# A change to a kernel

A Trainium2 kernel in raw Bass. Each change is traced through the code before it is run; then its result is given, and at the end why.

## The inputs

From the reference program:

~~~python
D_MODEL = 1024
BATCH = 1
SEQ = 512
DEPTH = 2
CHUNK = 64
GDN_HEADS = 8
GDN_DK = 128
GDN_DV = 128
GDN_CONV = 4
GDN_QK = GDN_HEADS * GDN_DK
GDN_V = GDN_HEADS * GDN_DV
GDN_IN = 2 * GDN_QK + 2 * GDN_V + 2 * GDN_HEADS
GDN_DT_MIN = 1e-3
GDN_DT_MAX = 1e-1
S5_GROUP = 16
S5_GROUPS = D_MODEL // S5_GROUP
S5_STATE = 64
S5_DT_MIN = 1e-3
S5_DT_MAX = 1e-1
D_FF = 11 * D_MODEL // 4
N_EXPERTS = 8
TOP_K = 2
D_FF_EXPERT = D_FF // 2
N_EVEN = (DEPTH + 1) // 2
N_ODD = DEPTH // 2
ALPHA = (2 * DEPTH) ** 0.25
BETA_INIT = (8 * DEPTH) ** -0.25
LN_EPS = 1e-5
NORM_EPS = 1e-6
HEAD_DIM = 64
A_HEADS = 6
A_NOPE = 64
A_ROPE = 32
A_V = 64
Q_LORA = 768
KV_LORA = 256
ROPE_THETA = 10000.0
B_HEADS = 6
DILATED_PATTERNS = ((128, 1), (512, 4), (2048, 16))
C_HEADS = 4
IDX_HEADS = 8
IDX_DIM = 64
TOPK_MAX = 256
Q_BLOCK = 128
A_WIDTH = A_HEADS * A_V
B_WIDTH = B_HEADS * HEAD_DIM
C_WIDTH = C_HEADS * HEAD_DIM
MIX_WIDTH = A_WIDTH + B_WIDTH + C_WIDTH
N_ALIBI = B_HEADS + C_HEADS
def setup_inputs(seed=0):
    out = dict(first_inputs(seed))
    for name, value in second_inputs(seed + 1).items():
        if name != "x":
            out[name + "_2"] = value
    return out
def setup_inputs(seed=0):
    import zlib
    import numpy as np
    out = dict(_drawn_inputs(seed))
    spreads = {}
    factors = {'gdn_norm_g': 6.693,
     's5_lam_re': 8.0,
     's5_lam_im': 3.652,
     's5_log_dt': 3.563,
     's5_b_re': 4.418,
     's5_b_im': 4.339,
     's5_c_re': 4.316,
     's5_c_im': 4.614,
     'moe_b_router': 8.0,
     'b_ada_2': 6.07,
     'q_norm_g_2': 8.0,
     'kv_norm_g_2': 8.0,
     'w_uk_2': 2.756}
    for name, (base, spread) in spreads.items():
        noise = np.random.default_rng([zlib.crc32(name.encode()), seed]).standard_normal(out[name].shape)
        drawn = base * np.exp(spread * noise) if base else spread * noise
        out[name] = jnp.asarray(drawn.astype(out[name].dtype))
    for name, factor in factors.items():
        out[name] = (out[name] * factor).astype(out[name].dtype)
    return out
~~~

## The kernel

This version passes the check below. Parts that the changes do not touch are left out, as marked.

~~~python
from contextlib import ExitStack
import numpy as np
import concourse.bass as bass
from concourse import mybir
F32 = mybir.dt.float32
F32R = mybir.dt.float32r
ALU = mybir.AluOpType
ACT = mybir.ActivationFunctionType
AX_X = mybir.AxisListType.X
P = 128
D = 1024
KD = D // P
S = 512
# ... lines 14 to 26 left out
FT = FF_PART // P
# ... lines 28 to 30 left out
RING_COLS = 2080
UP_COLS = 256
class Weights:
# ... lines 34 to 42 left out
        for src in sources:
# ... lines 44 to 46 left out
    def view(self, index, lo=False):
        src, slot, _ = self.tiles[index]
        k, n = src.shape[1], src.shape[2]
        return (self.ring_r if lo else self.ring)[:, slot, 0:k * n].rearrange("p (k n) -> p k n", n=n)
    def flat(self, stage, i):
        src, slot, _ = self.tiles[self.first[stage] + i]
        return [r[:, slot, 0:src.shape[1] * src.shape[2]] for r in (self.ring, self.ring_r)]
    def arrived(self, eng, stage, i):
        _, slot, ready = self.tiles[self.first[stage] + i]
# ... lines 56 to 63 left out
    def load(self, sp, index):
        src, slot, _ = self.tiles[index]
        sp.dma_start(self.view(index), src).then_inc(self.loaded[slot], 16)
# ... lines 67 to 82 left out
class Program:
    def __init__(self, nc, ctx):
        self.nc, self.ctx = nc, ctx
        self.sets = [[ctx.enter_context(nc.semaphore(f"{w}_{i}")) for i in range(56)] for w in ("even", "odd")]
        self.turn, self.dirty = 0, []
    def sbuf(self, name, shape, ctx=None):
# ... lines 89 to 91 left out
        self.prog, self.name = prog, name
        self.loads, self.after = None, None
# ... lines 94 to 101 left out
    def counter(self, name):
        self.taken.append(self.free.pop(0))
        return self.taken[-1]
# ... lines 105 to 111 left out
        def _(sp):
            for s in self.prog.dirty:
                sp.sem_clear(s)
            if self.loads:
                self.loads(sp)
            self.prog.weights.fill(sp, self.name)
        self.block_ctx.__exit__(None, None, None)
        self.prog.dirty, self.prog.turn = self.taken, 1 - self.prog.turn
# ... lines 120 to 148 left out
        x, _ = W.flat(self.name, j)
# ... lines 150 to 152 left out
        for cs, _ in self.pieces(j):
# ... lines 154 to 179 left out
def hi_slots(prog, own, name):
    return own.enter_context(prog.nc.sbuf_tensor(name, [P, 2, RING_COLS], F32R))[:, :, :]
def load_meanwhile(st, pairs):
    landed = st.counter("landed")
    @st.sync
    def _(sp):
        for dst, src in pairs:
            sp.dma_start(dst, src).then_inc(landed, 16)
        sp.wait_ge(landed, 16 * len(pairs))
def project(prog, name, srcs, groups, hi=None, meanwhile=()):
# ... lines 190 to 196 left out
        _, _, width, tok, rows, _, _ = groups[i]
# ... lines 198 to 251 left out
        def _(act):
            def copy_out(i, g):
                if by_act[i]:
                    act.wait_ge(product, i + 1)
                    nc.scalar.activation(g[5], result(i), g[6] or ACT.Copy).then_inc(act_copied, 1)
            in_turn(lambda j: tiles.split_hi(act, j), copy_out)
        @st.vector
        def _(dve):
            def copy_out(i, g):
                if not by_act[i]:
                    dve.wait_ge(product, i + 1)
                    nc.vector.tensor_copy(g[5], result(i)).then_inc(dve_copied, 1)
            in_turn(lambda j: tiles.split_lo(dve, j), copy_out)
def turn_split(prog, name, jobs, meanwhile=()):
# ... lines 266 to 271 left out
        def _(pe):
            for i, (sources, _, _) in enumerate(jobs):
                if i >= 8:
                    pe.wait_ge(lo_done, i - 7)
                for j, s in enumerate(sources):
                    m = nc.tensor.transpose(ps[:, i % 8, j * P:(j + 1) * P], s, prog.ident)
                m.then_inc(turned, 1)
        @st.scalar
        def _(act):
            for i, (_, hi, _) in enumerate(jobs):
                act.wait_ge(turned, i + 1)
                nc.scalar.activation(hi, ps[:, i % 8, :], ACT.Copy).then_inc(hi_done, 1)
        @st.vector
        def _(dve):
            for i, (_, hi, lo) in enumerate(jobs):
                dve.wait_ge(hi_done, i + 1)
                nc.vector.tensor_tensor(lo, ps[:, i % 8, :], hi.bitcast(F32), ALU.subtract).then_inc(lo_done, 1)
def transpose_stage(prog, name, jobs, pool_side=None):
# ... lines 290 to 297 left out
        def _(pe):
            for i, (sources, _) in enumerate(jobs):
                if i >= 8:
                    pe.wait_ge((act_copied, dve_copied)[i % 2], (i - 8) // 2 + 1)
                for j, s in enumerate(sources):
                    m = nc.tensor.transpose(ps[:, i % 8, j * P:(j + 1) * P], s, ident)
                m.then_inc(turned, 1)
# ... lines 305 to 309 left out
        def _(act):
            for i in range(0, len(jobs), 2):
                act.wait_ge(turned, i + 1)
                nc.scalar.activation(jobs[i][1], fit(jobs[i][1], out(i)), ACT.Copy).then_inc(act_copied, 1)
        @st.vector
        def _(dve):
            for i in range(1, len(jobs), 2):
                dve.wait_ge(turned, i + 1)
                nc.vector.tensor_copy(jobs[i][1], fit(jobs[i][1], out(i))).then_inc(dve_copied, 1)
# ... lines 319 to 321 left out
def out_norm(prog, name, gb_src, gate=None, feature=None, last=False, split=True):
# ... lines 323 to 332 left out
    with ExitStack() as own:
# ... lines 334 to 338 left out
        with Stage(prog, name) as st:
            turned, x_hi_done, x_lo_done = st.counter("turned"), st.counter("x_hi_done"), st.counter("x_lo_done")
            product, gated, added = st.counter("product"), st.counter("gated"), st.counter("added")
            landed, dve_link, var_ready = st.counter("landed"), st.counter("dve_link"), st.counter("var_ready")
# ... lines 343 to 347 left out
            def _(sp):
                sp.dma_start(gb[:, :, :], gb_src).then_inc(landed, 16)
                if last:
                    W.fill(sp, name)
                    for t in range(NT):
                        sp.wait_ge(normed, t + 1)
                        sp.dma_start(prog.out[t * P:(t + 1) * P, :], x_tok[:, t, :]).then_inc(stored, 16)
                    sp.wait_ge(stored, 16 * NT)
# ... lines 356 to 435 left out
            def _(dve):
# ... lines 437 to 496 left out
                dve.wait_ge(landed, 16)
# ... lines 498 to 508 left out
def layer_norm(prog, name, gb_src, last=False, split=True, meanwhile=()):
    nc, ps, acc, x_tok = prog.nc, prog.ps, prog.acc, prog.x_tok
    with ExitStack() as own:
# ... lines 512 to 517 left out
        with Stage(prog, name) as st:
            landed, loaded = st.counter("landed"), st.counter("loaded")
# ... lines 520 to 524 left out
            def _(sp):
                sp.dma_start(gb[:, :, :], gb_src).then_inc(landed, 16)
                for dst, src in meanwhile:
                    sp.dma_start(dst, src).then_inc(loaded, 16)
# ... lines 529 to 549 left out
            def _(dve):
# ... lines 551 to 557 left out
                def centre(t):
                    if t == 0:
                        dve.wait_ge(landed, 16)
# ... lines 561 to 578 left out
            def _(act):
                for t in range(NT):
                    act.wait_ge(var_ready, t + 1)
                    nc.scalar.activation(sd[:, t:t + 1], var[:, t:t + 1], ACT.Sqrt).then_inc(sd_ready, 1)
                if not last:
                    for t in range(NT):
                        for h in range(2) if split else (0,):
                            act.wait_ge(turned, 2 * t + h + 1)
                            nc.scalar.activation(dst(prog.x_hi if split else prog.x_feat, t, h), bank(t, h), ACT.Copy
                                                 ).then_inc(act_copied, 1)
            @st.tensor
            def _(pe):
                if not last:
                    for t in range(NT):
                        pe.wait_ge(done, t + 1)
                        for k in range(KD):
                            m = nc.tensor.transpose(ps[:, 2 * t + k // 4, (k % 4) * P:(k % 4 + 1) * P],
                                                    x_tok[:, t, k * P:(k + 1) * P], prog.ident)
                            if k % 4 == 3:
                                m.then_inc(turned, 1)
# ... lines 599 to 611 left out
            def _(pool):
                nc.gpsimd.memset(padded[:, :, 0:PAD], 0.0).then_inc(zeroed, 1)
                for f in range(NQK):
                    pool.wait_ge(activated, f + 1)
                    if f >= 2:
                        pool.wait_ge(summed, f - 1)
                    nc.gpsimd.tensor_tensor(sq[:, f % 2, :], dests[f], dests[f], ALU.mult).then_inc(squared, 1)
# ... lines 619 to 683 left out
    (g, beta, G, beG, kd, eL, t0, t1, ln_rk, G_less, beta_rk, eps_q) = tabs
# ... lines 685 to 828 left out
        def _(act):
            for i in range(HG):
                act.wait_ge(shifted, i + 1)
                nc.scalar.activation(dec[:, i, :], dec[:, i, :], ACT.Exp).then_inc(decayed, 1)
                if i >= 2:
                    act.wait_ge(scaled, i - 1)
                nc.scalar.activation(eg[:, i % 2, :], ps[:, 4 * (i % 2), :], ACT.Exp).then_inc(grown, 1)
        @st.gpsimd
        def _(pool):
            for i in range(HG):
                d = dec[:, i, :].rearrange("p (c n) -> p c n", n=P)
                pool.wait_ge(decayed, i + 1)
                nc.gpsimd.tensor_tensor(d, d, prog.tri.unsqueeze(1).to_broadcast([P, NCH, P]), ALU.mult
                                        ).then_inc(masked, 1)
                pool.wait_ge(grown, i + 1)
                pool.wait_ge(product, 3 * i + 3)
                nc.gpsimd.tensor_tensor(q[:, h0 + i, :], q[:, h0 + i, :], eg[:, i % 2, :], ALU.mult
                                        ).then_inc(scaled, 1)
# ... lines 847 to 864 left out
        def _(pool):
            for n in range(N):
                level, i = divmod(n, HG)
                if n >= 2:
                    pool.wait_ge(u_ready, n - 1)
                nc.gpsimd.tensor_tensor(blocks(part[:, n % 2, :]), blocks(am[:, i, 0:W]),
                                        prog.level_masks[:, level, :].unsqueeze(1).to_broadcast([P, NCH, HB]),
                                        ALU.mult).then_inc(cut, 1)
                if n == 1:
                    nc.gpsimd.memset(inv_t[:, :, :], 0.0).then_inc(cleared, 1)
# ... lines 875 to 962 left out
        def _(dve):
            for c in range(NCH):
                nc.vector.tensor_tensor(heads(vb[:, c, :]), heads(v_tok[:, c, hs]),
                                        beta[:, c, h0:h0 + HG].unsqueeze(2).to_broadcast([P, HG, P]),
                                        ALU.mult).then_inc(vb_ready, 1)
            for c in range(NCH):
                dve.wait_ge(u_ready, c + 1)
                nc.vector.tensor_copy(u[:, c, :], ps[:, c, :]).then_inc(u_copied, 1)
        @st.gpsimd
        def _(pool):
            for c in range(NCH):
                nc.gpsimd.tensor_tensor(heads(kb[:, c, :]), heads(k_tok[:, c, hs]),
                                        beG[:, c, h0:h0 + HG].unsqueeze(2).to_broadcast([P, HG, P]),
                                        ALU.mult).then_inc(kb_ready, 1)
            pool.wait_ge(kb_ready, NCH)
            for c in range(NCH):
                nc.gpsimd.tensor_tensor(heads(k_tok[:, c, hs]), heads(k_tok[:, c, hs]),
                                        kd[:, c, h0:h0 + HG].unsqueeze(2).to_broadcast([P, HG, P]), ALU.mult)
# ... lines 981 to 997 left out
        def _(act):
            for i in range(HG):
                act.wait_ge(w_ready, i + 1)
                nc.scalar.activation(w_t[:, i, :], ps[:, 4 + i, :], ACT.Copy).then_inc(w_copied, 1)
# ... lines 1002 to 1097 left out
        def new(name, shape, c=own):
            return prog.sbuf(name, shape, c)
# ... lines 1100 to 1103 left out
        g, beta, _, beG, kd, eL, _, _, ln_rk, G_less, beta_rk, eps_q = tabs
# ... lines 1105 to 1108 left out
        prog.level_masks = masks[:, :].rearrange("p (l n) -> p l n", n=HB)
# ... lines 1110 to 1144 left out
GROUPS, GC, GP = 64, 16, 64
PAIRS = GROUPS // 2
STEP = P // GC
NJ = S // STEP
# ... lines 1149 to 1162 left out
class S5Constants:
    def __init__(self, prog, own):
# ... lines 1165 to 1168 left out
        self.bbar = prog.sbuf("s5_bbar", [P, 2, PAIRS, GC], own)
        self.pw = prog.sbuf("s5_pow", [P, 2, STEP + 1, PAIRS], own)
        self.a8 = prog.sbuf("s5_a8", [P, 2, 2, PAIRS], own)
class Parameters:
    QUADS = 4
    FIRST_SPLIT, PER_SPLIT = 9, 2
    BLOCKS = 3 * D // P
    def __init__(self, prog, st, inp, s5):
        self.prog, self.nc, self.inp, self.s5 = prog, prog.nc, inp, s5
# ... lines 1178 to 1182 left out
        room = prog.x_tok[:, :, :].rearrange("p t n -> p (t n)")
        self.c, self.b, self.tmp = (room[:, i * D:(i + 1) * D].rearrange("p (r q c) -> p r q c", r=2, c=GC) for i in range(3))
        n = self.QUADS * (STEP + 1) * GC
        self.q, self.q_tmp = (room[:, D + a * n:D + b * n].rearrange("p (r q i c) -> p r q i c", q=self.QUADS, c=GC, i=STEP + 1)
                              for a, b in ((0, 2), (2, 3)))
        self.row = room[:, 3 * D:4 * D]
        spare = prog.weights.ring[:, RAW, :]
        self.w = spare[:, 0:12 * PAIRS].rearrange("p (a q) -> p a q", q=PAIRS)
        self.ang = spare[:, 12 * PAIRS:(12 + 3 * (STEP + 1)) * PAIRS].rearrange("p (a i q) -> p a i q", a=3, q=PAIRS)
# ... lines 1192 to 1196 left out
    def first_loads(self, sp, x_tok_read):
# ... lines 1198 to 1200 left out
        for dst, src in ((self.b, slice(0, 2)), (self.c, slice(2, 4))):
            sp.dma_start(dst, self.inp["s5_bc"][:, src]).then_inc(self.bc_landed, 16)
# ... lines 1203 to 1206 left out
    def blocks_at(self, split):
        first = (split - self.FIRST_SPLIT) * self.PER_SPLIT
        return range(max(first, 0), min(max(first + self.PER_SPLIT, 0), DEPTH * self.BLOCKS))
    def load_block(self, sp, n):
        if n < DEPTH * self.BLOCKS:
            layer, i = divmod(n, self.BLOCKS)
# ... lines 1213 to 1230 left out
    def scalar(self, act, c):
        act_on = self.nc.scalar.activation
        (dt, xr, xi, t, em1, half), (mag, cos) = (self.w[:, i, :] for i in range(6)), (self.ang[:, i] for i in range(2))
        pow_im = self.s5.pw[:, 1]
# ... lines 1235 to 1237 left out
        if c == 2:
# ... lines 1239 to 1243 left out
            act_on(pow_im, pow_im, ACT.Sin).then_inc(self.acted, 1)
# ... lines 1245 to 1255 left out
    def angles(self, dve):
# ... lines 1257 to 1261 left out
        pow_im = self.s5.pw[:, 1]
        rep = [P, STEP + 1, PAIRS]
# ... lines 1264 to 1269 left out
        link(tt(pow_im, xi.unsqueeze(1).to_broadcast(rep), tau, ALU.mult))
        reduce_angle(nc, link, pow_im, tmp)
        link(nc.vector.tensor_copy(cos, pow_im))
        reduce_angle(nc, link, cos, tmp, np.pi / 2)
        nc.vector.memset(s1, 0.0).then_inc(self.to_act, 1)
    def poles(self, dve):
# ... lines 1276 to 1281 left out
        pow_re, pow_im, bbar, a8 = s5.pw[:, 0], s5.pw[:, 1], s5.bbar, s5.a8
        dve.wait_ge(self.acted, 6)
        link(tt(pow_re, mag, cos, ALU.mult))
        link(tt(pow_im, mag, pow_im, ALU.mult))
# ... lines 1286 to 1295 left out
        ai = pow_im[:, 1, :]
# ... lines 1297 to 1305 left out
        rep = [P, PAIRS, GC]
        frb, fib = fr.unsqueeze(2).to_broadcast(rep), fi.unsqueeze(2).to_broadcast(rep)
        tt(bbar[:, 0], b[:, 0], frb, ALU.mult)
        tt(tmp_b[:, 0], b[:, 1], fib, ALU.mult)
        tt(bbar[:, 1], b[:, 1], frb, ALU.mult)
        link(tt(tmp_b[:, 1], b[:, 0], fib, ALU.mult))
        tt(bbar[:, 0], bbar[:, 0], tmp_b[:, 0], ALU.subtract)
        link(tt(bbar[:, 1], bbar[:, 1], tmp_b[:, 1], ALU.add))
        for r in range(2):
            nc.vector.tensor_copy(a8[:, 0, r, :], pow_re[:, STEP, :])
        ts(a8[:, 1, 0, :], pow_im[:, STEP, :], -1.0, None, ALU.mult)
        link(nc.vector.tensor_copy(a8[:, 1, 1, :], pow_im[:, STEP, :]))
        dve.sem_inc(self.poles_done, 1)
    def output_powers(self, dve, n):
# ... lines 1320 to 1322 left out
        shape = [P, self.QUADS, STEP + 1, GC]
        c_re, c_im = (self.c[:, r, quad, :].unsqueeze(2).to_broadcast(shape) for r in range(2))
        re, im = (self.s5.pw[:, r].rearrange("p i q -> p q i")[:, quad, :].unsqueeze(3).to_broadcast(shape) for r in range(2))
# ... lines 1326 to 1335 left out
    def condition(self, dve, split):
        nc, link = self.nc, self.linked(dve)
        mods = self.prog.mods
        for n in self.blocks_at(split):
            layer, i = divmod(n, self.BLOCKS)
# ... lines 1341 to 1344 left out
                                           op0=ALU.mult, op1=ALU.mult, accum_out=mods[:, layer, i:i + 1]
                                           ).then_inc(self.weights_used, 1)
            if n == DEPTH * self.BLOCKS - 1:
                dve.wait_ge(self.weights_used, n + 1)
                dve.wait_ge(self.bias_landed, 16)
                link(nc.vector.tensor_tensor(mods, mods, self.prog.ada_par, ALU.add))
                for l in range(DEPTH):
# ... lines 1352 to 1358 stand in the diff
    with ExitStack() as own:
        tmp = prog.sbuf(name + "_tmp", [P, 2, PAIRS, GC], own)
        with Stage(prog, name) as st:
# ... lines 1362 to 1367 stand in the diff
                    proj.multiply(pe, f, range(KD))
            @st.scalar
            def _(act):
                def copy_out(f):
                    act.wait_ge(proj.product, f + 1)
                    nc.scalar.activation(u_feat[:, f].rearrange("p i j -> p j i"),
                                         proj.out(f).rearrange("p (j i) -> p j i", i=STEP), ACT.Copy).then_inc(proj.act_copied, 1)
                def store(f):
                    act.wait_ge(proj.act_copied, f + 1)
                    act.dma_start(prog.u_dram[f], u_feat[:, f].rearrange("p i j -> p (i j)")).then_inc(prog.u_stored, 16)
                proj.split_hi(act, 0)
                proj.split_hi(act, 1)
                for f in range(KD):
                    copy_out(f)
                    if f in (1, 3):
                        proj.split_hi(act, (f + 3) // 2)
                    store(f)
            @st.vector
            def _(dve):
                link = linker(dve, link_sem)
                def powers(taus):
                    real_powers(prog, dve, link, bbar, pow_re, pow_im, by_step[0], taus, tmp)
                    imaginary_powers(prog, nc.vector, tmp, link, bbar, pow_re, pow_im, by_step[1], taus)
                proj.split_lo(dve, 0)
                proj.split_lo(dve, 1)
                powers(BACK[0:3])
                proj.split_lo(dve, 2)
                powers(BACK[3:5])
                proj.split_lo(dve, 3)
                powers(BACK[5:])
def s5_tables(prog, name, p_t, into, u_blk, e_all):
# ... lines 1399 to 1413 stand in the diff
                if i >= 8:
                    pe.wait_ge((act_copied, dve_copied)[i % 2], (i - 8) // 2 + 1)
# ... lines 1416 to 1422 stand in the diff
                pe.wait_ge(dve_copied, min(4 + (n + 2) // 2, 8) if r == 0 else 8)
                for q in range(8 * b, 8 * b + 8):
                    for gp in range(2):
                        m = nc.tensor.matmul(ps[gp * GP:(gp + 1) * GP, n, (q % 8) * NJ:(q % 8 + 1) * NJ],
                                             into[:, r, q, gp * GP:(gp + 1) * GP], u_blk[:, PAIRS * gp + q, :],
                                             start=True, stop=True)
                m.then_inc(product, 1)
# ... lines 1430 to 1432 left out
        def e_out(n):
            return (e_all[:, :, n // 4, 8 * (n % 4):8 * (n % 4) + 8].rearrange("p j q -> p q j"),
                    ps[:, n, :].rearrange("p (q j) -> p q j", j=NJ))
        @st.scalar
        def _(act):
            for i in range(0, len(jobs), 2):
                act.wait_ge(turned, i + 1)
                nc.scalar.activation(*turned_out(i), ACT.Copy).then_inc(act_copied, 1)
            for n in range(0, 8, 2):
                act.wait_ge(product, n + 1)
                nc.scalar.activation(*e_out(n), ACT.Copy)
        @st.vector
        def _(dve):
            for i in range(1, len(jobs), 2):
                dve.wait_ge(turned, i + 1)
                nc.vector.tensor_copy(*turned_out(i)).then_inc(dve_copied, 1)
            for n in range(1, 8, 2):
                dve.wait_ge(product, n + 1)
                nc.vector.tensor_copy(*e_out(n))
BACK = [(t, STEP - 1 - t) for t in range(STEP)]
def real_powers(prog, dve, link, x, pow_re, pow_im, out, taus, tmp):
    nc = prog.nc
    for tau, at in taus:
        re, im = (p[:, tau, :].unsqueeze(2).to_broadcast([P, PAIRS, GC]) for p in (pow_re, pow_im))
# ... lines 1457 to 1459 left out
def imaginary_powers(prog, eng, tmp, link, x, pow_re, pow_im, out, taus):
    for tau, at in taus:
        re, im = (p[:, tau, :].unsqueeze(2).to_broadcast([P, PAIRS, GC]) for p in (pow_re, pow_im))
        eng.tensor_tensor(tmp[:, 0], x[:, 0], im, ALU.mult)
        link(eng.tensor_tensor(tmp[:, 1], x[:, 1], re, ALU.mult))
        link(eng.tensor_tensor(out[:, at], tmp[:, 0], tmp[:, 1], ALU.add))
def s5_layer(prog, inp, s5):
    nc, ps, W = prog.nc, prog.ps, prog.weights
    with ExitStack() as own:
        def new(name, shape, c=own):
            return prog.sbuf(name, shape, c)
# ... lines 1471 to 1490 stand in the diff
BLOCKS = 8
BLOCK = NJ // BLOCKS
def block_powers(prog, pool, link, a8, x, tmp, out_re, out_im):
    nc = prog.nc
    tt = nc.gpsimd.tensor_tensor
    def part(n, r):
# ... lines 1497 to 1502 left out
    while n < BLOCK:
# ... lines 1504 to 1506 left out
        t = [tmp[:, i * (BLOCK // 2):i * (BLOCK // 2) + n, j * PAIRS:(j + 1) * PAIRS] for i in range(2) for j in range(2)]
# ... lines 1508 to 1518 left out
def s5_scan(prog, h_all, e_all, a8, steps, powers, q_re, q_im):
    nc = prog.nc
    name = "s5_scan"
    h, e = (x.rearrange("p (b i) r q -> p b i (r q)", i=BLOCK) for x in (h_all, e_all))
    t0, t1, total = (steps[:, i] for i in range(3))
    wide = prog.x_feat.rearrange("p k n -> p (k n)").rearrange("p (a n) -> p a n", a=2)
    spare = prog.acc[:, 2, :].rearrange("p (a b n) -> p a b n", a=2, n=2 * PAIRS)
    with Stage(prog, name) as st:
# ... lines 1527 to 1530 left out
        def _(dve):
            link = linker(dve, link_sem)
            tt = nc.vector.tensor_tensor
            shape = [P, BLOCKS, 2 * PAIRS]
            one_re, one_im = (a8[:, i].rearrange("p r q -> p (r q)").unsqueeze(1).to_broadcast(shape) for i in range(2))
            link(nc.vector.tensor_copy(h[:, :, 1, :], e[:, :, 0, :]))
            for i in range(1, BLOCK):
                y, out = h[:, :, i, :], h[:, :, i + 1, :] if i + 1 < BLOCK else total
# ... lines 1539 to 1546 left out
            block_re, block_im = powers[:, 0, BLOCK - 1, :], powers[:, 1, BLOCK - 1, :]
            for b in range(1, BLOCKS - 1):
# ... lines 1549 to 1554 left out
            for b0, b1 in ((1, 5), (5, BLOCKS)):
                n = b1 - b0
                shape = [P, n, BLOCK - 1, 2 * PAIRS]
                w0, w1 = (wide[:, a, 0:n * (BLOCK - 1) * 2 * PAIRS].rearrange("p (b i n) -> p b i n", b=n, n=2 * PAIRS)
                          for a in range(2))
                def carry(cols):
                    return h[:, b0:b1, 0, cols].unsqueeze(2).to_broadcast([P, n, BLOCK - 1, cols.stop - cols.start])
                def power(part, cols):
                    return powers[:, part, 0:BLOCK - 1, cols].unsqueeze(1).to_broadcast([P, n, BLOCK - 1, cols.stop - cols.start])
# ... lines 1564 to 1570 left out
        def _(sp):
            for r, dst in enumerate((q_re, q_im)):
                sp.dma_start(dst[:, :, :, :], prog.q_dram[:, r]).then_inc(q_landed, 16)
            sp.wait_ge(q_landed, 32)
        @st.gpsimd
        def _(pool):
            link = linker(pool, pool_link)
            block_powers(prog, pool, link, a8, spare[:, 1], spare[:, 0], powers[:, 0], powers[:, 1]).then_inc(powers_ready, 1)
def s5_outputs(prog, name, bbar, q_re, q_im, u_blk, h_all, spare):
# ... lines 1580 to 1583 left out
    y = prog.scratch.rearrange("p (i q c) -> p q i c", i=STEP, c=GC)
    NS = GROUPS // GSTEP
# ... lines 1586 to 1589 left out
    with Stage(prog, name) as st:
# ... lines 1591 to 1594 left out
        def _(dve):
            for s in range(NS):
                if s < MIXES:
                    nc.vector.memset(mix[:, s], 0.0).then_inc(zeroed, 1)
                dve.wait_ge(lag_ready, s + 1)
                if s >= 2:
                    dve.wait_ge(placed[(s - 2) % MIXES], 16 * STEP * ((s - 2) // MIXES + 1))
                for gp in range(2):
                    m = nc.vector.tensor_copy(of_parity(lag[0:GC, s % 2], gp),
                                              ps[0:GC, 2 * (s % 2) + gp, :].rearrange("p (g n) -> p g n", n=P))
                m.then_inc(lag_copied, 1)
        @st.sync
        def _(sp):
            for s in range(NS):
                sp.wait_ge(zeroed, min(s + 1, MIXES))
                sp.wait_ge(lag_copied, s + 1)
                if s >= MIXES:
                    sp.wait_ge(y_ready, s - MIXES + 1)
                for i in range(STEP):
                    n = (STEP - i) * GC
                    sp.dma_start(mix[i * GC:(i + 1) * GC, s % MIXES, :, i * GC:], lag[0:GC, s % 2, :, 0:n]
                                 ).then_inc(placed[s % MIXES], 16)
        @st.tensor
        def _(pe):
            def lags(s):
                if s >= 2:
                    pe.wait_ge(lag_copied, s - 1)
                for g in range(GSTEP):
                    q, gp = divmod(s * GSTEP + g, 2)
                    rows = slice(gp * GP, (gp + 1) * GP)
                    out = ps[0:GC, 2 * (s % 2) + gp, (g // 2) * P:(g // 2 + 1) * P]
                    nc.tensor.matmul(out, bbar[rows, 0, q, :], flat(q_re[rows, q, 0:STEP, :]), start=True, stop=False)
                    m = nc.tensor.matmul(out, bbar[rows, 1, q, :], flat(q_im[rows, q, 0:STEP, :]), start=False, stop=True)
                m.then_inc(lag_ready, 1)
            def outs(s):
                pe.wait_ge(placed[s % MIXES], 16 * STEP * (s // MIXES + 1))
                if s >= 2:
                    pe.wait_ge(y_copied, s - 1)
                for pair in range(GSTEP // 2):
# ... lines 1634 to 1636 left out
                    for gp, rows, out in sides:
                        nc.tensor.matmul(out, u_blk[:, PAIRS * gp + q, :], mix[:, s % MIXES, 2 * pair + gp, :], start=True, stop=False)
                    for gp, rows, out in sides:
                        nc.tensor.matmul(out, h_all[rows, :, 0, q], flat(q_re[rows, q, 1:STEP + 1, :]), start=False, stop=False)
                    for gp, rows, out in sides:
                        m = nc.tensor.matmul(out, h_all[rows, :, 1, q], flat(q_im[rows, q, 1:STEP + 1, :]), start=False, stop=True)
# ... lines 1643 to 1650 left out
        def _(act):
            for s in range(NS):
                act.wait_ge(y_ready, s + 1)
                for gp in range(2):
                    rows = slice(gp * GP, (gp + 1) * GP)
                    m = nc.scalar.activation(y[rows, s * GSTEP // 2:(s + 1) * GSTEP // 2],
                                             ps[rows, 4 + 2 * (s % 2) + gp, :].rearrange("p (q i c) -> p q i c", i=STEP, c=GC),
                                             ACT.Copy)
                m.then_inc(y_copied, 1)
def s5_glu(prog, inp, u_feat, d_skip):
    nc, ps, W = prog.nc, prog.ps, prog.weights
    with ExitStack() as own:
        y_feat = prog.sbuf("s5_yfeat", [P, KD, STEP, NJ], own)
        hid = prog.sbuf("s5_hid", [P, KD, S], own)
        y = prog.scratch.rearrange("p (i n) -> p i n", i=STEP)
        with Stage(prog, "s5_gelu") as st:
# ... lines 1667 to 1671 left out
            def _(pe):
                for n, (qb, ih) in enumerate(jobs):
                    for i in range(4):
                        m = nc.tensor.transpose(ps[:, n, i * P:(i + 1) * P], y[:, 4 * ih + i, qb * P:(qb + 1) * P], prog.ident)
                    m.then_inc(turned, 1)
            @st.vector
            def _(dve):
# ... lines 1679 to 1682 left out
                for n, (qb, ih) in enumerate(jobs):
                    dve.wait_ge(turned, n + 1)
                    bank = ps[:, n, :].rearrange("p (i g j) -> p g i j", g=2, j=NJ)
                    for gp in range(2):
                        f, steps = gp * KD // 2 + qb, slice(4 * ih, 4 * ih + 4)
# ... lines 1688 to 1696 left out
            def _(act):
                for n, f in enumerate(features):
                    act.wait_ge(skipped, 4 * (n // 2 + 1))
                    nc.scalar.activation(hid[:, f, :].rearrange("p (j i) -> p i j", i=STEP), y_feat[:, f], ACT.Gelu
                                         ).then_inc(activated, 1)
                    act.wait_ge(activated, n + 1)
                    nc.scalar.activation(prog.x_hi[:, f, :], hid[:, f, :], ACT.Copy).then_inc(hi_done, 1)
# ... lines 1704 to 1763 left out
SLOTS = 192
# ... lines 1765 to 1773 left out
class PartStream:
    def __init__(self, prog, st, parts, w1, w3, w2, hi, lo):
        self.prog, self.parts, self.w = prog, parts, (w1, w3, w2)
        self.hi, self.lo = hi, lo
        self.landed = [st.counter(f"landed_{i}") for i in range(RAW)]
# ... lines 1779 to 1789 left out
    def load(self, sp, e, j):
        w1, w3, w2 = self.w
        if j < N_UP:
            c0, c1 = CHUNKS[j // 2]
            src = (w1, w3)[j % 2][bass.ds(e, 1), :, c0:c1]
        else:
            r = 2 * (j - N_UP)
            src = w2[bass.ds(e, 1), r * P:min(r + 2, FT) * P, :]
        sp.dma_start(self.view(self.prog.weights.ring, j % RAW, j), src.rearrange("a (k p) n -> p (a k) n", p=P)
                     ).then_inc(self.landed[j % RAW], 16)
# ... lines 1800 to 1812 left out
    def split_hi(self, act, e, j):
        act.wait_ge(self.landed[j % RAW], e * (16 * N_TILES // RAW) + 16 * (j // RAW + 1))
# ... lines 1815 to 1833 left out
def dense_parts(prog, st, buf, parts, w1, w3, w2, gates, beside=None):
# ... lines 1835 to 1955 left out
def sparse_parts(prog, st, buf, w1, w3, w2, gates, place, chosen, table, table_landed):
# ... lines 1957 to 2098 left out
    def vector(dve):
# ... lines 2100 to 2108 left out
        def x_lo(n):
            dve.wait_ge(x_hi_done, n * 3 + 3)
            for i in range(3):
                dst, src = x_piece(1, i)
                nc.vector.tensor_tensor(dst, src, x_piece(0, i)[0].bitcast(F32), ALU.subtract).then_inc(x_lo_done, 1)
# ... lines 2114 to 2190 left out
    def gpsimd(pool):
        def fetch(dst, src, at, sem):
# ... lines 2193 to 2199 left out
        def expert(e, last):
            for c in range(NC):
                ms = tiles_of_chunk(c)
                here = slice(ms[0], ms[-1] + 1)
                src, hi = tiled(prod, c), hid_hi[:, here, 0:SLOTS]
# ... lines 2205 to 2235 left out
def dense_buffers(prog, own, name):
    def new(n, shape, dt=F32R):
        return own.enter_context(prog.nc.sbuf_tensor(f"{name}_{n}", shape, dt))
# ... lines 2239 to 2252 left out
def moe_experts(prog, name, w, gates, place, chosen, flag):
    with ExitStack() as own:
        dense_buf = dense_buffers(prog, own, name + "_dense")
    with ExitStack() as own:
        def new(n, shape, dt=F32R):
            return own.enter_context(prog.nc.sbuf_tensor(f"{name}_{n}", shape, dt))
# ... lines 2259 to 2287 left out
def router(prog, inp, gates, place, left, flag):
    nc, ps = prog.nc, prog.ps
    FILL, TAKEN = -3.0e38, -2.0e38
    with ExitStack() as own:
# ... lines 2292 to 2307 left out
        with Stage(prog, "moe_router") as st:
            landed, loaded, var_ready, sd_ready = (st.counter(n) for n in ("landed", "loaded", "var_ready", "sd_ready"))
# ... lines 2310 to 2315 left out
            def _(sp):
                sp.dma_start(gb[:, :, :], inp["ln_gb"][2]).then_inc(landed, 16)
                for dst, src in ((w[:, :, :], inp["moe_wr"]), (bias[:, :], inp["moe_br"])):
                    sp.dma_start(dst, src).then_inc(loaded, 16)
                for t in range(NT):
                    sp.wait_ge(normed, t + 1)
                    sp.dma_start(prog.x_rows[t * P:(t + 1) * P, :], x_tok[:, t, :]).then_inc(stored, 16)
                sp.wait_ge(stored, 16 * NT)
# ... lines 2324 to 2355 left out
            def _(dve):
# ... lines 2357 to 2382 left out
                dve.wait_ge(landed, 16)
# ... lines 2384 to 2529 left out
        x, _ = self.W.flat(self.name, j)
# ... lines 2531 to 2544 left out
        _, _, width, tok, _, _ = self.groups[i]
        return self.ps[:, self.banks[i % len(self.banks)], 0:S if tok is None else width]
    def multiply(self, pe, i, ks, leave_at=0):
        tile, c, width, tok, _, _ = self.groups[i]
# ... lines 2549 to 2591 left out
    def __init__(self, prog, st, heads, mem, o_banks, y, choice=None, reload=None):
        self.prog, self.nc, self.ps = prog, prog.nc, prog.ps
        self.heads, self.o_banks, self.y, self.choice, self.reload = heads, o_banks, y, choice, reload
        self.s_sb, self.p_t, self.small = mem
        self.units = [(2 * pair + side, t) for pair in range(len(heads) // 2) for t in reversed(range(NT)) for side in range(2)]
        self.steps = len(self.units) + 4
# ... lines 2598 to 2718 left out
def attention_index(prog, name, l, groups, hi, qi, ki, wi, relu, causal, choice, loads, table_loads):
# ... lines 2720 to 2722 left out
    with Stage(prog, name) as st:
        proj = Projection(prog, st, name, hi, (prog.x_lo, prog.x_hi), groups, (4, 5, 6, 7))
        modulated, x_hi_ready, x_ready = st.counter("modulated"), st.counter("x_hi_ready"), st.counter("x_ready")
        doubled, landed = st.counter("doubled"), st.counter("landed")
        i_ready, relued, summed = st.counter("i_ready"), st.counter("relued"), st.counter("summed")
        link_sem = st.counter("dve_link")
        before = sum(g[0] <= WI_TILE for g in groups)
# ... lines 2730 to 2732 left out
        def _(sp):
            for dst, src in loads:
                sp.dma_start(dst, src).then_inc(landed, 16)
            for (dst, src), table_loaded in table_loads:
                sp.dma_start(dst, src).then_inc(table_loaded, 16)
            sp.wait_ge(*proj.copied(0))
            sp.dma_start(ki[IDX_DIM:2 * IDX_DIM, :], ki[0:IDX_DIM, :]).then_inc(doubled, 16)
            sp.wait_ge(doubled, 16)
            sp.wait_ge(landed, 16 * len(loads))
# ... lines 2742 to 2781 left out
        def _(dve):
# ... lines 2783 to 2806 left out
            dve.wait_ge(landed, 16 * len(loads))
# ... lines 2808 to 2906 left out
def attention_selected(prog, name, att_args, c_all, kr, qa, ka, va, rope, tmp, rope_load):
# ... lines 2908 to 2918 left out
    with Stage(prog, name) as st:
# ... lines 2920 to 2924 left out
        landed = st.counter("landed")
        @st.sync
        def _(sp):
            sp.dma_start(*rope_load).then_inc(landed, 16)
            sp.wait_ge(landed, 16)
# ... lines 2930 to 2936 left out
        def _(pe):
            def job(n):
# ... lines 2939 to 2941 left out
                if kind == "rot":
                    if x:
                        pe.wait_ge(*copied(jobs.index(("q", x - 1))))
                    else:
                        pe.wait_ge(landed, 16)
# ... lines 2947 to 2989 left out
        def _(pool):
            pool.wait_ge(landed, 16)
            for n, (kind, r) in enumerate(jobs):
                if kind == "rot":
                    pool.wait_ge(product, n + 1)
                    nc.gpsimd.tensor_tensor(xs[r], xs[r], cos, ALU.mult).then_inc(cosined, 1)
        @st.vector
        def _(dve):
            link = linker(dve, link_sem)
            def copy_out(n):
# ... lines 3000 to 3008 left out
                if x == 0:
                    dve.wait_ge(landed, 16)
# ... lines 3011 to 3026 left out
def attention_latent(prog, name, l, groups, hi, att_args, y, gate, mod_gate):
    nc, ps, mods = prog.nc, prog.ps, prog.mods
    LATE, A_PAIRS = GATE_ORDER[0] * UP_COLS // P, A_HEADS // 2
    with Stage(prog, name) as st:
# ... lines 3031 to 3036 left out
        done = [proj.finished(slots[2 * s]) + proj.finished(slots[2 * s + 1]) for s in range(att.steps)]
        first_batch = KD - LATE - 1
        @st.tensor
        def _(pe):
# ... lines 3041 to 3050 left out
            for step in range(att.steps):
                att.step(pe, step, dense)
        @st.scalar
        def _(act):
# ... lines 3055 to 3063 left out
            for step in range(att.steps):
# ... lines 3065 to 3078 left out
        def _(pool):
            pool.wait_ge(silued, 1)
            for k in range(A_PAIRS, KD):
                nc.gpsimd.tensor_tensor(y[:, k, :], y[:, k, :], gate[:, k, :], ALU.mult)
        @st.vector
        def _(dve):
# ... lines 3085 to 3087 left out
            for step in range(att.steps):
# ... lines 3089 to 3105 left out
def attention_layer(prog, inp, l, last):
    def new(name, shape, c):
        return prog.sbuf(f"{name}_{l}", shape, c)
    y = prog.scratch.rearrange("p (k n) -> p k n", n=S)
    NB, NC_ = B_HEADS // 2, C_HEADS // 2
    with ExitStack() as own:
        gate = new("gate", [P, KD, S], own)
        choice = Selection(prog, gate[:, :, :].rearrange("p k n -> p (k n)"), new("top", [P, 8], own)[:, :])
        mem = new("s_sb", [P, Units.NS, S], own), new("p_t", [P, 2, S], own), new("att_small", [P, 4, 4], own)
        with ExitStack() as first:
            c_all = new("c_all", [P, KD, S], first)
        c_hi = own.enter_context(prog.nc.sbuf_tensor(f"c_hi_{l}", [P, 2, KD * S // 2], F32R))
# ... lines 3118 to 3137 left out
        with ExitStack() as pair:
            qb, kb = (new(n, [P, NB, S], pair) for n in ("qb", "kb"))
            vb = new("vb", [P, NT, B_HEADS * HD], pair)
            with ExitStack() as early:
                qi, ki = new("qi", [P, IDX_HEADS // 2, S], early), new("ki", [P, S], early)
                wi, relu = new("wi", [P, NT, IDX_HEADS], early), new("relu", [P, 2, S], early)
                hi = early.enter_context(prog.nc.sbuf_tensor(f"index_hi{l}", [P, KD * UP_COLS], F32R))
# ... lines 3145 to 3161 left out
            def reload(act, h):
                if h + TABLES <= CAUSAL_TABLE:
                    (dst, src), sem = load_table(h + TABLES)
                    act.dma_start(dst, src).then_inc(sem, 16)
# ... lines 3166 to 3193 left out
def plan_rest(prog, W, inp):
    W.plan("s5_u", col_tiles(inp["s5_w_in"][0], UP_COLS))
    prog.q_dram = prog.nc.dram_tensor("s5_q", (P, 2, PAIRS, STEP + 1, GC), F32).ap()
    prog.mods = prog.sbuf("mods", [P, DEPTH, 3 * KD])[:, :, :]
    prog.ada_par = prog.sbuf("ada_par", [P, DEPTH, 3 * KD])[:, :, :]
    glu = col_tiles(inp["s5_w_glu"][0], UP_COLS)
    W.plan("s5_glu", [t for pair in zip(glu[:D // UP_COLS], glu[D // UP_COLS:]) for t in pair])
    W.hold("moe")
    prog.slot_table = inp["slot_table"]
    prog.x_rows = prog.nc.dram_tensor("x_rows", (S, D), F32).ap()
    prog.y_rows = prog.nc.dram_tensor("y_rows", (EXPERTS, SLOTS, D), F32).ap()
    prog.table_loaded = [prog.ctx.enter_context(prog.nc.semaphore(f"table_loaded_{i}")) for i in range(TABLES)]
    prog.table_loads = [0] * TABLES
# ... lines 3207 to 3212 stand in the diff
            lambda: layer_norm(prog, "moe_ln", inp["ln_gb"][3], split=False),
            lambda: attention_layer(prog, inp, 0, False),
            lambda: attention_layer(prog, inp, 1, True)]
def lay_out_rest(f, arr, rep):
    def lanes(a):
        a = a.reshape((2, PAIRS, GP) + a.shape[2:])
        return np.moveaxis(a, 1, 2).reshape((P, PAIRS) + a.shape[3:])
    vec = [lanes(f["s5_lam_re"][0]), lanes(f["s5_lam_im"][0]),
           lanes(np.broadcast_to(f["s5_log_dt"][0][:, None], (GROUPS, GP)))]
    arr["s5_par"] = np.concatenate([f["s5_d"][0].reshape(KD, P).T] + vec + [rep(np.arange(STEP + 1, dtype=np.float32))], axis=1)
# ... lines 3223 to 3250 left out
def build(nc, inp, out):
    with ExitStack() as ctx:
        prog = Program(nc, ctx)
        prog.out = out
        prog.ps = ctx.enter_context(nc.psum_tensor("ps", [P, 8, BANK], F32))
        def twins(name, shape):
            with ExitStack() as first:
                plain = prog.sbuf(name, shape, first)
            return plain, ctx.enter_context(nc.sbuf_tensor(name + "_r", shape, F32R))
        ring, ring_r = twins("ring", [P, RING, RING_COLS])
        loaded = [ctx.enter_context(nc.semaphore(f"weights_loaded_{i}")) for i in range(RING)]
        used = ctx.enter_context(nc.semaphore("weights_used"))
        W = prog.weights = Weights(ring, ring_r, loaded, used)
        prog.x_tok = prog.sbuf("x_tok", [P, NT, D])
        (prog.x_feat, prog.x_hi), (prog.x_free, prog.x_lo) = (
            (a[:, :, :], b[:, :, :]) for a, b in (twins(n, [P, KD, S]) for n in ("x_feat", "x_free")))
        prog.acc, acc_r = twins("acc", [P, NT, D])
        prog.split_scratch = acc_r[:, :, :].rearrange("p t n -> p (t n)").rearrange("p (a n) -> p a n", a=2)
        prog.scratch = prog.acc[:, :, :].rearrange("p t n -> p (t n)")
        cst = prog.sbuf("cst", [P, 3 * P])
        prog.ident, prog.ones, prog.tri = (cst[:, i * P:(i + 1) * P] for i in range(3))
        eps = prog.sbuf("eps", [P, 2])
        prog.eps_norm, prog.eps_qk = eps[:, 0:1], eps[:, 1:2]
# ... lines 3274 to 3282 left out
        with Stage(prog, "setup") as st:
            landed, eps_set = st.counter("landed"), st.counter("eps_set")
            @st.sync
            def _(sp):
                sp.dma_start(prog.x_tok[:, :, :], inp["x"][0].rearrange("(t p) n -> p t n", p=P)).then_inc(landed, 16)
                sp.dma_start(cst[:, :], inp["cst"][:, 0:3 * P]).then_inc(landed, 16)
                sp.wait_ge(landed, 32)
            @st.gpsimd
            def _(pool):
                nc.gpsimd.memset(eps[:, 0:1], NORM_EPS)
                nc.gpsimd.memset(eps[:, 1:2], NORM_EPS * P)
# ... lines 3294 to 3298 left out
        steps = [
# ... lines 3300 to 3302 left out
        for step in steps:
# ... lines 3304 to 3328 left out
~~~

## The check

Each version is built for the chip and then run in the instruction-level simulator with its race detector on. The run must end, and the outputs must be finite and agree with the reference within bounds. A version can fail by a data race, a semaphore race, a deadlock, NaN or inf, wrong values, a read of memory that it has not written, or a refusal by the build. The simulator fills memory that was never written with NaN and refuses most reads of bytes that still belong to an earlier tile.

## Change 1, to the kernel above

~~~diff
--- before.py
+++ after.py
@@ -1352,7 +1352,7 @@
                     scale = mods[:, l, KD:2 * KD]
                     m = nc.vector.tensor_scalar(scale, scale, 1.0, None, ALU.add)
                 link(m)
-def s5_project(prog, name, u_feat, pow_re, pow_im, bbar, p_t):
+def s5_project(prog, name, u_feat, u_blk, pow_re, pow_im, bbar, p_t):
     nc = prog.nc
     groups = [(f // 2, (f % 2) * P, P, None, [(ALL, ALL, None)], "act") for f in range(KD)]
     by_step = [p_t[:, r].rearrange("p q i c -> p i q c") for r in range(2)]
@@ -1362,6 +1362,14 @@
             proj = Projection(prog, st, name, [prog.split_scratch[:, i, :] for i in range(2)], (prog.x_hi, prog.x_lo), groups,
                               (0, 1, 2, 3))
             link_sem = st.counter("dve_link")
+            @st.sync
+            def _(sp):
+                G = P // GC
+                for f in range(KD):
+                    sp.wait_ge(prog.u_stored, 16 * (f + 1))
+                    src = prog.u_dram[f].rearrange("(g c) (i j) -> i c g j", c=GC, j=NJ)
+                    for i in range(STEP):
+                        sp.dma_start(u_blk[i * GC:(i + 1) * GC, f * G:(f + 1) * G, :], src[i]).then_inc(prog.u_landed, 16)
             @st.tensor
             def _(pe):
                 for f in range(KD):
@@ -1399,15 +1407,8 @@
     nc, ps, ident = prog.nc, prog.ps, prog.ident
     jobs = [(r, q0) for r in range(2) for q0 in range(0, PAIRS, 4)]
     with Stage(prog, name) as st:
-        landed = st.counter("landed")
         turned, act_copied, dve_copied = st.counter("turned"), st.counter("act_copied"), st.counter("dve_copied")
         product = st.counter("product")
-        @st.sync
-        def _(sp):
-            sp.wait_ge(prog.u_stored, 16 * KD)
-            src = prog.u_dram.rearrange("f (g c) (i j) -> i c (f g) j", c=GC, j=NJ)
-            for i in range(STEP):
-                sp.dma_start(u_blk[i * GC:(i + 1) * GC, :, :], src[i]).then_inc(landed, 16)
         @st.tensor
         def _(pe):
             for i, (r, q0) in enumerate(jobs):
@@ -1416,7 +1417,7 @@
                 for j in range(4):
                     m = nc.tensor.transpose(ps[:, i % 8, j * P:(j + 1) * P], p_t[:, r, q0 + j].rearrange("p i c -> p (i c)"), ident)
                 m.then_inc(turned, 1)
-            pe.wait_ge(landed, 16 * STEP)
+            pe.wait_ge(prog.u_landed, 16 * STEP * KD)
             for n in range(8):
                 r, b = divmod(n, 4)
                 pe.wait_ge(act_copied, min(4 + (n + 2) // 2, 8) if r == 0 else 8)
@@ -1471,20 +1472,22 @@
         u_feat = new("s5_ufeat", [P, KD, STEP, NJ])
         with ExitStack() as core:
             pw, bbar = s5.pw, s5.bbar
-            u_blk = prog.x_free.rearrange("p k n -> p (k n)").rearrange("p (g j) -> p g j", j=NJ)
+            u_blk = new("s5_ublk", [P, GROUPS, NJ], core)[:, :, :]
             he = new("s5_he", [P, 2, NJ * 2 * PAIRS], core)
             h_all = he[:, 0, :].rearrange("p (j r q) -> p j r q", r=2, q=PAIRS)
             e_all = he[:, 1, :].rearrange("p (j r q) -> p j r q", r=2, q=PAIRS)
             p_t = he[:, :, :].rearrange("p r (q i c) -> p r q i c", q=PAIRS, c=GC)
             layer_norm(prog, "ffn_ln", inp["ln_gb"][1])
-            s5_project(prog, "s5_u", u_feat, pw[:, 0], pw[:, 1], bbar, p_t)
+            s5_project(prog, "s5_u", u_feat, u_blk, pw[:, 0], pw[:, 1], bbar, p_t)
             with ExitStack() as phase:
                 into = new("s5_into", [P, 2, PAIRS, P], phase)
                 s5_tables(prog, "s5_tables", p_t, into, u_blk, e_all)
             with ExitStack() as phase:
                 q_re, q_im = (new(f"s5_q{r}", [P, PAIRS, STEP + 1, GC], phase) for r in range(2))
-                steps = new("s5_steps", [P, 3, BLOCKS, 2 * PAIRS], phase)
-                powers = new("s5_powers", [P, 2, BLOCK, 2 * PAIRS], phase)
+                room = prog.x_free.rearrange("p k n -> p (k n)")
+                n_steps, n_powers = 3 * BLOCKS * 2 * PAIRS, 2 * BLOCK * 2 * PAIRS
+                steps = room[:, 0:n_steps].rearrange("p (a b n) -> p a b n", a=3, n=2 * PAIRS)
+                powers = room[:, n_steps:n_steps + n_powers].rearrange("p (a b n) -> p a b n", a=2, n=2 * PAIRS)
                 s5_scan(prog, h_all, e_all, s5.a8, steps, powers, q_re, q_im)
                 s5_outputs(prog, "s5_outputs", bbar, q_re, q_im, u_blk, h_all, he[:, 1, :])
         s5_glu(prog, inp, u_feat, s5.d_skip)
@@ -3207,6 +3210,7 @@
     for l in range(DEPTH):
         plan_attention(W, inp, l)
     prog.u_stored = prog.ctx.enter_context(prog.nc.semaphore("u_stored"))
+    prog.u_landed = prog.ctx.enter_context(prog.nc.semaphore("u_landed"))
     prog.u_dram = prog.nc.dram_tensor("u_turn", (KD, P, S), F32).ap()
 def rest_steps(prog, inp):
     return [lambda: moe_layer(prog, inp),
~~~

### Trace

1. The hunks, in order.
 - `s5_project` gains a parameter `u_blk`.
 - `s5_project` gains an `@st.sync` block. It waits on `prog.u_stored` for each `f`, then issues eight loads from `prog.u_dram[f]` into `u_blk`, each adding 16 to `prog.u_landed`.
 - `s5_tables` loses its counter `landed` and its sync block (one wait for `16 * KD`, eight loads).
 - The PE wait in `s5_tables` becomes `prog.u_landed >= 16 * STEP * KD`.
 - In `s5_layer`, `u_blk` leaves `x_free` for a new tensor `s5_ublk` in `core`, and the call passes it.
 - `steps` and `powers` leave their own tensors for slices of `x_free`.
 - The plan creates one global semaphore, `u_landed`.

2. Shapes of the new loads. STEP = 128 / 16 = 8, NJ = 512 / 8 = 64, G = 8, KD = 8. `prog.u_dram[f]` is (128, 512). The rearrange to `i c g j` gives (8, 16, 8, 64), so `src[i]` is (16, 8, 64). The destination is partitions 16i to 16i+15, groups 8f to 8f+7, 64 columns: the same shape. For f = 0, i = 0 it is partitions 0..15, groups 0..7. For f = 3, i = 4 it is partitions 64..79, groups 24..31. For f = 7, i = 7 it is partitions 112..127, groups 56..63. All 64 groups on all 128 partitions are written, under the name `u_blk`. The removed form had `(f g)` as its group index, which equals 8f + g. The layout is unchanged, and partitions are selected by dim 0 only.

3. Is the final count on `u_landed` right? Eight values of `f` times eight of `i` is 64 DMAs, adding 1024. PE waits for 16 * 8 * 8 = 1024. That is the whole total, so no mixture of partial completions can satisfy it early. The semaphore lives in `prog.ctx`, not in a stage's set, so the `sem_clear` over `prog.dirty` does not reach it while DMAs remain in flight across the stage boundary. The printed path uses it once.

4. Does anything overlap `u_blk` during projection? Projection reads `prog.x_hi` and `prog.x_lo`, and `x_lo` is the twin of `x_free`. The old placement would have been overwritten under PE, but the new `s5_ublk` is separate from it. `tmp` in `s5_project` and `into` in `s5_tables` are allocated while `core` is open, so neither shares its bytes. Later readers are PE in `s5_tables`, behind the count of step 3, and PE in `s5_outputs`, a later stage. This access closes.

5. `steps` and `powers` in `x_free`. n_steps = 3 * 8 * 64 = 1536, and BLOCK = 8 gives n_powers = 2 * 8 * 64 = 1024. They occupy columns 0..1535 and 1536..2559 out of 4096. The rearranges give [P, 3, 8, 64] and [P, 2, 8, 64], equal to the removed shapes. In `s5_scan`, `wide` lies in `x_feat`, `spare` in `acc`, and `h` and `e` in `he`, all elsewhere. `x_lo` was last read by PE in the projection stage, before `s5_tables` and the scan. Pool writes `powers` and raises `powers_ready`; both operands are fp32 in SBUF, which Pool may access. `s5_outputs` previously ran with `u_blk` live in `x_free`, so its own buffers were already kept off that region.

6. Space. The new tensor is 64 * 64 * 4 = 16,384 bytes per partition. The removals give back 6,144 + 4,096 = 10,240 bytes in the scan phase only, where growth is 6,144. The total cannot be formed from the printed lines, because RING and other allocations are left out. Nothing printed shows it exceeded.

7. Can the sync block starve the weight loads? The stage exit places `self.prog.weights.fill(sp, self.name)` after the body, so the new waits precede it. The eight outputs need four weight tiles of 256 columns. If all four were requested by earlier fills, the projection proceeds; if the ring holds fewer, SP would wait for outputs that need tiles behind it. RING and `fill` are left out, so a deadlock is not established. Even in that case the first waits, on `f = 0` and `f = 1`, would depend only on early tiles.

8. Now the intermediate waits. The writer is:
 `act.wait_ge(proj.act_copied, f + 1)`
 `act.dma_start(prog.u_dram[f], ...).then_inc(prog.u_stored, 16)`
 The reader is `sp.wait_ge(prog.u_stored, 16 * (f + 1))`, followed by loads of `prog.u_dram[f]`. Does reaching 16 mean that store 0 has landed? ACT never waits on `u_stored`. After issuing store 0 it waits for `act_copied >= 2`, which is its own copy of group 1, then issues store 1. Nothing orders the completion of store 0 before that.

9. Run f = 0. Each store has 128 partitions outermost, so it uses up to 16 DMA engines, each adding 1 when its share lands. Store 0 may have added 15 while its last share is outstanding. Store 1 can then add 1 from an engine that finished earlier, and `u_stored` reads 16. SP passes its wait and loads `u_dram[0]` while one share of store 0 is unwritten. The Trainium skill's DMA page describes exactly this: two DMAs in flight on one semaphore allow the wait for the first to pass on the second's increments, and completion is not FIFO per issuing engine.

10. Could the spacing by compute close it? Take f = 3: the wait is 64, four stores are expected, and store 4 requires only `act_copied >= 5`. No edge from completion of store 3 leads there. At f = 7 the threshold is 128, the full total, so only that wait is exact. The removed block had this last kind alone, `16 * KD`. The loads for f = 0..6 now rely on inexact thresholds. The shared ACT queue does not help, since increments arrive per engine.

11. Does another wait protect the read of `u_dram[f]`? The sync block has no other wait before its loads, and `act_copied` covers only the SBUF source of the store. `proj.product` covers PSUM. By contrast, waits on part of a stream of DMAs in the printed code use per-slot semaphores such as `placed[s % MIXES]` and `self.loaded[slot]`. The suspicion stands.

12. Weighing. Destination coverage, the final landing count, the `x_free` reuse and operand legality close. The ring order and the space total remain open but unsupported. The ambiguity on `u_stored` is structural: for f = 0..6 a wait can be met by increments of different stores. The DRAM read hazard follows from it, but the semaphore condition comes first. The forecast is a semaphore race reported in the `s5_u` stage, at an early `sp.wait_ge(prog.u_stored, 16 * (f + 1))`.

Verdict before the run: it fails with a semaphore race (chance of passing: 14 in 100).

### Result

The version failed with a semaphore race.

~~~text
SemaphoreRace: Activation (I-8536) increments semaphore 221:u_stored from 16 to 32 and is not ordered after SP (I-8667)'s wait for it >= 16, which can be met by Activation (I-8529) (incremented it to 16) and also by this update: on hardware the wait may pass after either.
~~~

## Trying a fix

Steps 8 to 10 found this: I-8529 and I-8536 are two of ACT's stores, both counted on `u_stored`, and I-8667 is SP's wait for 16. Each store needs its own count; a wait on ACT between stores would also do, but would hold up its copies.

~~~diff
--- before.py
+++ after.py
@@ -1363,9 +1363,10 @@
                               (0, 1, 2, 3))
             link_sem = st.counter("dve_link")
+            stored = [st.counter(f"stored_{f}") for f in range(KD)]
             @st.sync
             def _(sp):
                 G = P // GC
                 for f in range(KD):
-                    sp.wait_ge(prog.u_stored, 16 * (f + 1))
+                    sp.wait_ge(stored[f], 16)
                     src = prog.u_dram[f].rearrange("(g c) (i j) -> i c g j", c=GC, j=NJ)
                     for i in range(STEP):
@@ -1383,5 +1384,5 @@
                 def store(f):
                     act.wait_ge(proj.act_copied, f + 1)
-                    act.dma_start(prog.u_dram[f], u_feat[:, f].rearrange("p i j -> p (i j)")).then_inc(prog.u_stored, 16)
+                    act.dma_start(prog.u_dram[f], u_feat[:, f].rearrange("p i j -> p (i j)")).then_inc(stored[f], 16)
                 proj.split_hi(act, 0)
                 proj.split_hi(act, 1)
@@ -3210,5 +3211,4 @@
     for l in range(DEPTH):
         plan_attention(W, inp, l)
-    prog.u_stored = prog.ctx.enter_context(prog.nc.semaphore("u_stored"))
     prog.u_landed = prog.ctx.enter_context(prog.nc.semaphore("u_landed"))
     prog.u_dram = prog.nc.dram_tensor("u_turn", (KD, P, S), F32).ap()
~~~

Each `stored[f]` receives one increment of 16, so SP's wait is exact, and SP has waited for all eight before the next stage clears them. The eight counters come from the stage's set of 56; the number already taken by `Projection` is not printed, but likely leaves room. The larger risk is step 7: SP now waits before its weight fill, and the first fault may have hidden a deadlock. Passing is still likelier than not. Chance of passing: 77 in 100.

The patched version passed the check.

The run confirms that one counter per store closes the race, that the stage's set of 56 has room for eight more, a guess in the forecast since `Projection`'s own count is not printed, and that SP's waits ahead of the weight fill do not deadlock. The patched version was not run on a chip. It is a cure: the per-`f` loads stay, and no wait or overlap is given up.

## Why change 1 failed

The rule that decides the case: where a wait counts a DMA's increment, an increment that it did not count is safe only when it is ordered after the wait or after the increments that the wait counted. Store f + 1 is ordered after neither, since ACT has no wait on `u_stored`. The Trainium skill's DMA page gives the hardware side: increments of two DMAs in flight on one semaphore fill each other's count.

The original kernel had the same stores on the same semaphore. The single wait for `16 * KD` = 128, the whole total, protected it.

The fault is real on a chip: the wait may pass early, and stale data could then reach `u_blk`.

The trace in hindsight. The forecast was right. Steps 8 and 9 decided it, and both hold; step 10 correctly separates the seven partial thresholds, 16 to 112, from the exact 128.

Recounted: 8 * 8 DMAs give 1024 on `u_landed`; 1536 + 1024 = 2560 of 4096 columns; 16,384 - 10,240 = 6,144 bytes.

Steps 6 and 7 left the space total and the ring order open because lines are left out. The patched version keeps the same buffers, and SP still waits per `f` ahead of `weights.fill`, so its pass settles both for the build and the simulator. Step 12's DRAM hazard was not reported separately; the per-store counters remove it.

To carry over. When one wait for the full total of several DMAs is split into waits for partial totals, check whether a later DMA on the same semaphore can be in flight before the earlier one completes. If it can, a threshold of 16 * (f + 1) does not show that DMA f has landed, even when one engine issues them all.
